# Weight slabs interleaved on the host and read with a column stride as the stationary operand, one step per weight matrix; product variants and tail matmuls removed

A Trainium2 kernel in Tile, reviewed for correctness before it was run.

## The reference

~~~python
import jax, jax.numpy as jnp
from jax import lax
import numpy as np
D_MODEL = 2048
BATCH = 1
SEQ = 256
DEPTH = 1
CHUNK = 64
D_RNN = 2048
LRU_BLOCKS = 8
LRU_BLOCK_W = D_RNN // LRU_BLOCKS
LRU_C = 8.0
CONV_A_WIDTH = 4
D_CONV = 2048
CONV_B_WIDTH = 3
D_FF = 4 * D_MODEL
EPS = 1e-6
SPLIT_SIZES = (D_RNN, D_RNN, D_CONV, D_CONV, D_CONV, D_MODEL, D_MODEL)
SPLIT_POINTS = tuple(int(v) for v in np.cumsum(SPLIT_SIZES)[:-1])
N_IN = int(sum(SPLIT_SIZES))
kernel_name = "hybrid_rglru_shortconv_gated_trunk"
def _rmsnorm(x, g):
    xf = x.astype(jnp.float32)
    y = xf * lax.rsqrt(jnp.mean(xf * xf, axis=-1, keepdims=True) + EPS)
    return (y * g.astype(jnp.float32)).astype(x.dtype)
def _causal_dwconv(x, w):
    k, c = w.shape
    return lax.conv_general_dilated(
        x, w[:, None, :].astype(x.dtype), window_strides=(1,), padding=[(k - 1, 0)],
        dimension_numbers=("NWC", "WIO", "NWC"), feature_group_count=c)
def _lru_combine(left, right):
    a_l, b_l = left
    a_r, b_r = right
    return a_l * a_r, a_r * b_l + b_r
def _rg_lru(x, wr, br, wi, bi, lam):
    bsz, s, c = x.shape
    xb = x.reshape(bsz, s, LRU_BLOCKS, LRU_BLOCK_W)
    r = jax.nn.sigmoid(jnp.einsum("bsnh,nhk->bsnk", xb, wr) + br).reshape(bsz, s, c)
    i = jax.nn.sigmoid(jnp.einsum("bsnh,nhk->bsnk", xb, wi) + bi).reshape(bsz, s, c)
    log_a = -LRU_C * r.astype(jnp.float32) * jax.nn.softplus(-lam.astype(jnp.float32))
    a = jnp.exp(log_a)
    mult = jnp.sqrt(-jnp.expm1(2.0 * log_a))
    b = mult * (i * x).astype(jnp.float32)
    _, h = lax.associative_scan(_lru_combine, (a, b), axis=1)
    return h.astype(x.dtype)
def _layer(x, g1, w_in, b_in, conv_a_w, conv_a_b, lru_wr, lru_br, lru_wi, lru_bi, lru_lam,
           conv_b_w, w_pa, w_pb, w_o, g2, w_mlp1, w_mlp2):
    h = _rmsnorm(x, g1)
    z = jnp.einsum("bsd,dn->bsn", h, w_in) + b_in
    xa, ya, cb, cc, cx, ga, gb = jnp.split(z, SPLIT_POINTS, axis=-1)
    xa = _causal_dwconv(xa, conv_a_w) + conv_a_b
    xa = _rg_lru(xa, lru_wr, lru_br, lru_wi, lru_bi, lru_lam)
    out_a = jnp.einsum("bsc,cd->bsd", xa * jax.nn.gelu(ya), w_pa)
    out_b = jnp.einsum("bsc,cd->bsd", cb * _causal_dwconv(cc * cx, conv_b_w), w_pb)
    merged = jax.nn.sigmoid(ga) * out_a + jax.nn.sigmoid(gb) * out_b
    x = x + jnp.einsum("bsd,de->bse", merged, w_o)
    h2 = _rmsnorm(x, g2)
    u = jnp.square(jax.nn.relu(jnp.einsum("bsd,df->bsf", h2, w_mlp1)))
    return x + jnp.einsum("bsf,fd->bsd", u, w_mlp2)
def setup_inputs(seed: int = 0) -> dict:
    key = jax.random.key(seed)
    ks = jax.random.split(key, 24)
    f32 = jnp.float32
    L = DEPTH
    def nrm(k, shape, scale):
        return jax.random.normal(k, shape, f32) * scale
    u = jax.random.uniform(ks[10], (L, D_RNN), f32, minval=0.9, maxval=0.999)
    p = u ** (1.0 / LRU_C)
    lru_lam = jnp.log(p) - jnp.log1p(-p)
    return {
        "x": nrm(ks[0], (BATCH, SEQ, D_MODEL), 1.0),
        "norm1_g": 1.0 + nrm(ks[1], (L, D_MODEL), 0.02),
        "w_in": nrm(ks[2], (L, D_MODEL, N_IN), D_MODEL ** -0.5),
        "b_in": nrm(ks[3], (L, N_IN), 0.02),
        "conv_a_w": nrm(ks[4], (L, CONV_A_WIDTH, D_RNN), CONV_A_WIDTH ** -0.5),
        "conv_a_b": nrm(ks[5], (L, D_RNN), 0.02),
        "lru_wr": nrm(ks[6], (L, LRU_BLOCKS, LRU_BLOCK_W, LRU_BLOCK_W), LRU_BLOCK_W ** -0.5),
        "lru_br": nrm(ks[7], (L, LRU_BLOCKS, LRU_BLOCK_W), 0.02),
        "lru_wi": nrm(ks[8], (L, LRU_BLOCKS, LRU_BLOCK_W, LRU_BLOCK_W), LRU_BLOCK_W ** -0.5),
        "lru_bi": nrm(ks[9], (L, LRU_BLOCKS, LRU_BLOCK_W), 0.02),
        "lru_lam": lru_lam,
        "conv_b_w": nrm(ks[11], (L, CONV_B_WIDTH, D_CONV), CONV_B_WIDTH ** -0.5),
        "w_pa": nrm(ks[12], (L, D_RNN, D_MODEL), D_RNN ** -0.5),
        "w_pb": nrm(ks[13], (L, D_CONV, D_MODEL), D_CONV ** -0.5),
        "w_o": nrm(ks[14], (L, D_MODEL, D_MODEL), D_MODEL ** -0.5),
        "norm2_g": 1.0 + nrm(ks[15], (L, D_MODEL), 0.02),
        "w_mlp1": nrm(ks[16], (L, D_MODEL, D_FF), D_MODEL ** -0.5),
        "w_mlp2": nrm(ks[17], (L, D_FF, D_MODEL), D_FF ** -0.5),
        "final_g": 1.0 + nrm(ks[18], (D_MODEL,), 0.02),
    }
def reference(x, norm1_g, w_in, b_in, conv_a_w, conv_a_b, lru_wr, lru_br, lru_wi, lru_bi,
              lru_lam, conv_b_w, w_pa, w_pb, w_o, norm2_g, w_mlp1, w_mlp2, final_g):
    for l in range(DEPTH):
        x = _layer(x, norm1_g[l], w_in[l], b_in[l], conv_a_w[l], conv_a_b[l], lru_wr[l], lru_br[l],
                   lru_wi[l], lru_bi[l], lru_lam[l], conv_b_w[l], w_pa[l], w_pb[l], w_o[l],
                   norm2_g[l], w_mlp1[l], w_mlp2[l])
    return _rmsnorm(x, final_g)
_drawn_inputs = setup_inputs
def setup_inputs(seed=0):
    import zlib
    import numpy as np
    out = dict(_drawn_inputs(seed))
    spreads = {}
    factors = {'norm1_g': 2.891,
     'lru_br': 64.0,
     'lru_bi': 64.0,
     'norm2_g': 11.921,
     'final_g': 8.073,
     'b_in': 3.78,
     'conv_a_b': 8.0}
    for name, (base, spread) in spreads.items():
        noise = np.random.default_rng([zlib.crc32(name.encode()), seed]).standard_normal(out[name].shape)
        drawn = base * np.exp(spread * noise) if base else spread * noise
        out[name] = __import__('jax').numpy.asarray(drawn.astype(out[name].dtype))
    for name, factor in factors.items():
        out[name] = (out[name] * factor).astype(out[name].dtype)
    return out
~~~

## The kernel before

This version passed the check below.

~~~python
from contextlib import ExitStack
import numpy as np
import concourse.bass as bass
import concourse.tile as tile
from concourse import mybir
from concourse._compat import with_exitstack
F32 = mybir.dt.float32
F32R = mybir.dt.float32r
AF = mybir.ActivationFunctionType
ALU = mybir.AluOpType
P = 128
S = 256
D = 2048
NT = D // P
NB = 8
DFF = 8192
NF = DFF // P
HALF = 8
EPS = 1e-6
LOOK = 3
AHEAD = 300
WAKE = 9
SPLIT = 18
PARAMS = [("g1", NT), ("g2", NT), ("gf", NT), ("b_in", 7 * NT), ("ca_w", 4 * NT), ("ca_b", NT),
          ("br", NT), ("bi", NT), ("lam", NT), ("cb_w", 3 * NT), ("eye", P)]
OFF = {}
_n = 0
for _name, _w in PARAMS:
    OFF[_name] = _n
    _n += _w
NPAR = _n
Z_XA, Z_YA, Z_CB, Z_CC, Z_CX, Z_GA, Z_GB = (i * NT for i in range(7))
class Weights:
    def __init__(self, tc, raw_pool, hi_pool, lo_pool, slabs):
        self.tc, self.nc, self.slabs = tc, tc.nc, slabs
        self.raw_pool, self.hi_pool, self.lo_pool = raw_pool, hi_pool, lo_pool
        self.made = []
        self.at = 0
    def split(self, hi, lo, raw):
        with self.tc.high_priority(AHEAD):
            self.nc.scalar.copy(hi, raw)
            self.nc.vector.tensor_tensor(lo, raw, hi.bitcast(F32), ALU.subtract)
    def make(self):
        i = len(self.made) % (LOOK + 1)
        raw = self.raw_pool.tile([P, HALF * P], F32, name="raw")
        hi = self.hi_pool.tile([P, HALF * P], F32R, name="whi%d" % i)
        lo = self.lo_pool.tile([P, HALF * P], F32R, name="wlo%d" % i)
        if len(self.made) < LOOK:
            self.hi_pool.tile([P, 8], F32, name="hgap%d" % i)
            self.lo_pool.tile([P, 8], F32, name="lgap%d" % i)
        self.nc.sync.dma_start(raw, self.slabs[len(self.made)])
        self.split(hi, lo, raw)
        self.made.append((hi, lo))
    def ahead(self, n):
        while len(self.made) < min(len(self.slabs), self.at + n):
            self.make()
    def take(self):
        self.ahead(1 + LOOK)
        got = self.made[self.at]
        self.made[self.at] = None
        self.at += 1
        return got
@with_exitstack
def trunk(ctx: ExitStack, tc: tile.TileContext, xT, xt, par, w_in, w_lru, w_pa, w_pb, w_o, w_1, w_2, out):
    nc = tc.nc
    big = ctx.enter_context(tc.tile_pool(name="big", bufs=1))
    keep = ctx.enter_context(tc.tile_pool(name="keep", bufs=1))
    rawp = ctx.enter_context(tc.tile_pool(name="rawp", bufs=4))
    hip = ctx.enter_context(tc.tile_pool(name="hip", bufs=1))
    lop = ctx.enter_context(tc.tile_pool(name="lop", bufs=1))
    wk = ctx.enter_context(tc.tile_pool(name="wk", bufs=3))
    psz = ctx.enter_context(tc.tile_pool(name="psz", bufs=6, space=bass.MemoryType.PSUM))
    psl = ctx.enter_context(tc.tile_pool(name="psl", bufs=2, space=bass.MemoryType.PSUM))
    def gap(pool, n, name):
        pool.tile([P, n // 4], F32, name=name)
    def moving(i):
        return big.tile([P, NT, 2, S], F32R, name="big%d" % i)
    slabs = []
    def unit(w, j, nh):
        for c in range(nh):
            slabs.append(w[j, c])
    for g in range(NB):
        for z in (Z_XA, Z_YA, Z_CB, Z_CC, Z_CX):
            if g > 0 or z not in (Z_XA, Z_YA):
                unit(w_in, z + 2 * g, 2)
                unit(w_in, z + 2 * g + 1, 2)
        slabs.append(w_lru[g])
    for j in range(NT):
        unit(w_in, Z_GA + j, 2)
        unit(w_in, Z_GB + j, 2)
        unit(w_pb, j, 2)
        unit(w_pa, j, 2)
    for j in range(NT):
        unit(w_o, j, 2)
    for h in range(2):
        for j in range(NF // 2):
            unit(w_1, h * (NF // 2) + j, 2)
        for j in range(NT):
            for c in range(4):
                slabs.append(w_2[j, h * 4 + c])
    W = Weights(tc, rawp, hip, lop, slabs)
    x = keep.tile([P, NT, S], F32, name="x")
    pr = keep.tile([P, NPAR], F32, name="pr")
    eye = pr[:, OFF["eye"]:OFF["eye"] + P]
    def pc(name, j):
        return pr[:, OFF[name] + j:OFF[name] + j + 1]
    def split(dst, src):
        nc.scalar.copy(dst[:, 0, :], src)
        nc.vector.tensor_tensor(dst[:, 1, :], src, dst[:, 0, :].bitcast(F32), ALU.subtract)
    def scaled_split(dst, src, g):
        nc.scalar.activation(dst[:, 0, :], src, AF.Copy, scale=g)
        nc.vector.scalar_tensor_tensor(dst[:, 1, :], src, g, dst[:, 0, :].bitcast(F32), ALU.mult, ALU.subtract)
    ones = keep.tile([P, P], F32, name="ones")
    nc.gpsimd.memset(ones, 1.0)
    rs1 = keep.tile([P, 1, S], F32, name="rs")
    rs = rs1[:, 0, :]
    eps = keep.tile([P, 1], F32, name="eps")
    nc.vector.memset(eps, EPS)
    sink = keep.tile([P, 1], F32, name="sink")
    keep.tile([P, 104], F32, name="space")
    nc.scalar.copy(sink, eps)
    ssq = keep.tile([P, S], F32, name="ssq")
    def total(parts):
        ps = psl.tile([P, 512], F32, name="psl")
        for i, sq in enumerate(parts):
            nc.tensor.matmul(ps[:, :S], ones, sq, start=i == 0, stop=i == len(parts) - 1)
        return ps[:, :S]
    def rsqrt(dst, parts):
        ps = total(parts)
        y = wk.tile([P, S], F32, name="t")
        nc.scalar.activation(y, ps, AF.Sqrt, scale=1.0 / D, bias=eps)
        m = wk.tile([P, S], F32, name="low")
        nc.vector.tensor_scalar(m, ps, 1.0 / D, EPS, ALU.mult, ALU.add)
        nc.vector.reciprocal(y, y)
        nc.vector.tensor_tensor(m, m, y, ALU.mult)
        nc.vector.scalar_tensor_tensor(m, m, -0.5, y, ALU.mult, ALU.mult)
        nc.vector.scalar_tensor_tensor(dst, m, 1.5, y, ALU.add, ALU.mult)
    xg = moving(0)
    gap(big, 128, "bgap0")
    awake = psl.tile([P, 512], F32, name="psl")
    for _ in range(WAKE):
        nc.tensor.matmul(awake[:, :P], ones, ones, start=True, stop=True)
    def load_x(k0, n):
        nc.sync.dma_start(x[:, k0:k0 + n, :], xT[:, k0:k0 + n, :])
        if k0 == 0:
            nc.sync.dma_start(pr[:, :NT], par[:, :NT])
        with tc.high_priority(AHEAD):
            for k in range(k0, k0 + n):
                scaled_split(xg[:, k], x[:, k, :], pc("g1", k))
    fhi = big.tile([P, NT // 2, 4, 2 * P], F32R, name="big1")
    gap(big, 128, "bgap1")
    flo = big.tile([P, NT // 2, 4, 2 * P], F32R, name="big2")
    for i in range(NT // 2):
        load_x(2 * i, 2)
        c, o = divmod(i, HALF // 2)
        raw = rawp.tile([P, 4, 2 * P], F32, name="raw")
        for q, z in enumerate((Z_XA, Z_YA)):
            nc.sync.dma_start(raw[:, 2 * q:2 * q + 2, :],
                              w_in[z:z + 2, c, :, o * 2 * P:(o + 1) * 2 * P].rearrange("m p n -> p m n"))
            if i == 0:
                W.split(fhi[:, i, 2 * q:2 * q + 2], flo[:, i, 2 * q:2 * q + 2], raw[:, 2 * q:2 * q + 2])
        if i:
            W.split(fhi[:, i], flo[:, i], raw)
    W.ahead(LOOK)
    places = ExitStack()
    w1 = places.enter_context(tc.tile_pool(name="w1", bufs=1))
    acc = keep.tile([P, 2, 4], F32, name="acc")
    for i, n in enumerate(("xc", "gy", "cb", "cc", "gate0", "gate1", "q", "v")):
        h, q = divmod(i, 4)
        part = w1.tile([P, 2, S], F32, name=n)
        nc.sync.dma_start(part, xt[h, :, q * 512:(q + 1) * 512])
        nc.scalar.activation(part, part, AF.Square, accum_out=acc[:, h, q:q + 1])
    nc.sync.dma_start(pr[:, NT:], par[:, NT:])
    def squares(src, j):
        if j == 0:
            nc.scalar.activation(ssq, src, AF.Square)
        else:
            sq = wk.tile([P, S], F32, name="s")
            nc.scalar.activation(sq, src, AF.Square)
            nc.vector.tensor_tensor(ssq, ssq, sq, ALU.add)
    lam = pr[:, OFF["lam"]:OFF["lam"] + NT]
    s4 = keep.tile([P, NT], F32, name="s4")
    sg = keep.tile([P, NT], F32, name="sg")
    sd = keep.tile([P, NT], F32, name="sd")
    s2 = keep.tile([P, NT], F32, name="s2")
    def decay():
        nc.scalar.activation(s2, lam, AF.Abs)
        nc.scalar.activation(sg, s2, AF.Sigmoid, scale=-1.0)
        nc.vector.tensor_scalar(sd, sg, -1.0, 2.0, ALU.mult, ALU.add)
        nc.vector.reciprocal(sd, sd)
        nc.vector.tensor_tensor(sg, sg, sd, ALU.mult)
        nc.vector.tensor_tensor(s2, sg, sg, ALU.mult)
        nc.vector.tensor_scalar(sd, s2, 1.0 / 17, 1.0 / 15, ALU.mult, ALU.add)
        for n in (13, 11, 9, 7, 5, 3, 1):
            nc.vector.tensor_tensor(sd, sd, s2, ALU.mult)
            nc.vector.tensor_scalar(sd, sd, 1.0 / n, None, ALU.add)
        nc.vector.tensor_tensor(sd, sd, sg, ALU.mult)
        nc.vector.tensor_scalar(s2, lam, -1.0, 0.0, ALU.mult, ALU.max)
        nc.vector.scalar_tensor_tensor(s2, sd, 2.0, s2, ALU.mult, ALU.add)
        nc.vector.tensor_scalar(s4, s2, -4.0, None, ALU.mult)
    def product(acts, k0, nh, side=1, turned=False):
        ps = psz.tile([P, 2, S], F32, name="psz")
        n = nh * HALF
        for c in range(nh):
            hi, lo = W.take()
            for k in range(HALF):
                a = acts(k0 + c * HALF + k)
                i = c * HALF + k
                b = slice(k * P, (k + 1) * P)
                if turned and 0 < i < n - 1:
                    nc.tensor.matmul(ps[:, side, :], lo[:, b], a[:, 0, :], start=False, stop=False)
                    nc.tensor.matmul(ps, hi[:, b], a, start=False, stop=False)
                else:
                    nc.tensor.matmul(ps, hi[:, b], a, start=i == 0, stop=False)
                    nc.tensor.matmul(ps[:, side, :], lo[:, b], a[:, 0, :], start=False, stop=i == n - 1)
        return ps
    def added(ps):
        low = wk.tile([P, S], F32, name="low")
        nc.scalar.copy(low, ps[:, 1, :])
        t = wk.tile([P, S], F32, name="t")
        nc.vector.tensor_tensor(t, ps[:, 0, :], low, ALU.add)
        return t
    def z_done(ps, j, dst, func):
        t = added(ps)
        nc.vector.tensor_tensor(t, t, rs, ALU.mult)
        nc.scalar.activation(dst, t, func, bias=pc("b_in", j))
    def z_product():
        return product(lambda k: xg[:, k], 0, 2)
    def z_tile(j, dst, func):
        z_done(z_product(), j, dst, func)
    def first_four():
        four = [psz.tile([P, 2, S], F32, name="psz") for _ in range(4)]
        for k in range(NT):
            c = slice(k % 2 * P, (k % 2 + 1) * P)
            for m in range(4):
                hi, lo = fhi[:, k // 2, m, c], flo[:, k // 2, m, c]
                nc.tensor.matmul(four[m], hi, xg[:, k], start=k == 0, stop=False)
                nc.tensor.matmul(four[m][:, 1, :], lo, xg[:, k, 0, :], start=False, stop=k == NT - 1)
        return four
    early = first_four()
    def first_norm():
        r = keep.tile([P, 2], F32, name="r")
        y = keep.tile([P, 2], F32, name="y")
        m = keep.tile([P, 2], F32, name="m")
        nc.vector.tensor_reduce(r, acc, mybir.AxisListType.X, ALU.add)
        nc.vector.tensor_scalar(r, r, 1.0 / D, EPS, ALU.mult, ALU.add)
        nc.scalar.activation(y, r, AF.Sqrt)
        nc.vector.reciprocal(y, y)
        nc.vector.tensor_tensor(m, r, y, ALU.mult)
        nc.vector.scalar_tensor_tensor(m, m, -0.5, y, ALU.mult, ALU.mult)
        nc.vector.scalar_tensor_tensor(m, m, 1.5, y, ALU.add, ALU.mult)
        ps = psl.tile([P, 512], F32, name="psl")
        for h in range(2):
            nc.tensor.matmul(ps[:, h * P:(h + 1) * P], m[:, h:h + 1].broadcast_to([P, P]), eye, start=True, stop=True)
        return nc.scalar.copy(rs, ps[:, :S]).ins
    ua = moving(1)
    ub = moving(2)
    with places:
        scaled = first_norm()
        def z_early(m, j, dst, func):
            with tc.issue_after(scaled):
                z_done(early[m], j, dst, func)
        for g in range(NB):
            xa = w1.tile([P, 2, S + 3], F32, name="xa")
            xc = w1.tile([P, 2, S], F32, name="xc")
            xs = w1.tile([P, 2, 2, S], F32R, name="xs")
            for m in range(2):
                j = 2 * g + m
                nc.gpsimd.memset(xa[:, m, 0:3], 0.0)
                if g == 0:
                    z_early(m, Z_XA + j, xa[:, m, 3:], AF.Identity)
                else:
                    z_tile(Z_XA + j, xa[:, m, 3:], AF.Identity)
                c = xc[:, m, :]
                nc.vector.tensor_scalar(c, xa[:, m, 3:], pc("ca_w", 3 * NT + j), pc("ca_b", j), ALU.mult, ALU.add)
                for tap in (2, 1, 0):
                    nc.vector.scalar_tensor_tensor(c, xa[:, m, tap:tap + S], pc("ca_w", tap * NT + j), c, ALU.mult, ALU.add)
                split(xs[:, m], c)
            gy = w1.tile([P, 2, S], F32, name="gy")
            for m in range(2):
                if g == 0:
                    z_early(2 + m, Z_YA + m, gy[:, m, :], AF.Gelu_apprx_tanh)
                else:
                    z_tile(Z_YA + 2 * g + m, gy[:, m, :], AF.Gelu_apprx_tanh)
            cb = w1.tile([P, 2, S], F32, name="cb")
            cc = w1.tile([P, 2, S], F32, name="cc")
            cx = w1.tile([P, 2, S + 2], F32, name="cx")
            for m in range(2):
                z_tile(Z_CB + 2 * g + m, cb[:, m, :], AF.Identity)
            for m in range(2):
                z_tile(Z_CC + 2 * g + m, cc[:, m, :], AF.Identity)
            for m in range(2):
                j = 2 * g + m
                nc.gpsimd.memset(cx[:, m, 0:2], 0.0)
                z_tile(Z_CX + j, cx[:, m, 2:], AF.Identity)
                nc.vector.tensor_tensor(cx[:, m, 2:], cx[:, m, 2:], cc[:, m, :], ALU.mult)
                c = cc[:, m, :]
                nc.vector.tensor_scalar(c, cx[:, m, 2:], pc("cb_w", 2 * NT + j), None, ALU.mult)
                for tap in (1, 0):
                    nc.vector.scalar_tensor_tensor(c, cx[:, m, tap:tap + S], pc("cb_w", tap * NT + j), c, ALU.mult, ALU.add)
                nc.vector.tensor_tensor(c, c, cb[:, m, :], ALU.mult)
                split(ub[:, j], c)
            if g == 0:
                with tc.issue_after(scaled):
                    decay()
            hi, lo = W.take()
            gates = []
            for q in range(2):
                ps = psl.tile([P, 2, S], F32, name="psl")
                for m in range(2):
                    for k in range(2):
                        o = ((q * 2 + k) * 2 + m) * P
                        nc.tensor.matmul(ps[:, m, :], hi[:, o:o + P], xs[:, k, 0, :], start=k == 0, stop=False)
                        nc.tensor.matmul(ps[:, m, :], hi[:, o:o + P], xs[:, k, 1, :], start=False, stop=False)
                        nc.tensor.matmul(ps[:, m, :], lo[:, o:o + P], xs[:, k, 0, :], start=False, stop=k == 1)
                t = w1.tile([P, 2, S], F32, name="gate%d" % q)
                for m in range(2):
                    nc.scalar.activation(t[:, m, :], ps[:, m, :], AF.Sigmoid, bias=pc("br" if q == 0 else "bi", 2 * g + m))
                gates.append(t)
            r, i = gates
            for m in range(2):
                nc.scalar.activation(r[:, m, :], r[:, m, :], AF.Tanh, scale=s4[:, 2 * g + m:2 * g + m + 1])
            q = w1.tile([P, 2, S], F32, name="q")
            nc.vector.tensor_scalar(q, r, -1.0, 1.0, ALU.mult, ALU.add)
            nc.vector.reciprocal(q, q)
            v = w1.tile([P, 2, S], F32, name="v")
            nc.vector.tensor_scalar(v, r, -1.0, 1e-30, ALU.mult, ALU.max)
            rt = w1.tile([P, 2, S], F32, name="rt")
            nc.scalar.activation(rt, v, AF.Sqrt)
            nc.vector.scalar_tensor_tensor(r, r, 1.0, q, ALU.add, ALU.mult)
            nc.vector.tensor_tensor(q, q, i, ALU.mult)
            nc.vector.tensor_tensor(q, q, xc, ALU.mult)
            nc.vector.scalar_tensor_tensor(q, rt, 2.0, q, ALU.mult, ALU.mult)
            for m in range(2):
                nc.vector.tensor_tensor_scan(v[:, m, :], r[:, m, :], q[:, m, :], 0.0, ALU.mult, ALU.add)
            nc.vector.tensor_tensor(v, v, gy, ALU.mult)
            for m in range(2):
                split(ua[:, 2 * g + m], v[:, m, :])
    big2 = ctx.enter_context(tc.tile_pool(name="big2", bufs=1, reuse_waits="tile"))
    big2.tile([P, 24], F32, name="space2")
    mg = big2.tile([P, NT, 2, S], F32R, name="mg")
    for j in range(NT):
        sa = wk.tile([P, S], F32, name="s")
        sb = wk.tile([P, S], F32, name="s")
        z_tile(Z_GA + j, sa, AF.Sigmoid)
        z_tile(Z_GB + j, sb, AF.Sigmoid)
        tb = added(product(lambda k: ub[:, k], 0, 2))
        nc.vector.tensor_tensor(sb, sb, tb, ALU.mult)
        ta = added(product(lambda k: ua[:, k], 0, 2))
        nc.vector.tensor_tensor(sa, sa, ta, ALU.mult)
        nc.vector.tensor_tensor(sa, sa, sb, ALU.add)
        split(mg[:, j], sa)
    xh = moving(0)
    for j in range(NT):
        t = added(product(lambda k: mg[:, k], 0, 2))
        nc.vector.tensor_tensor(x[:, j, :], x[:, j, :], t, ALU.add)
        scaled_split(xh[:, j], x[:, j, :], pc("g2", j))
        squares(x[:, j, :], j)
    for h in range(2):
        u = [big2.tile([P, NT, 2, S], F32R, name="mg") if h == 1 and c == 0 else moving(c + 1) for c in range(2)]
        for f in range(NF // 2):
            t = added(product(lambda k: xh[:, k], 0, 2, side=1 - h))
            v = wk.tile([P, S], F32, name="s")
            nc.vector.scalar_tensor_tensor(v, t, 0.0, t, ALU.max, ALU.mult)
            if h == 1:
                nc.vector.tensor_tensor(v, v, rs, ALU.mult)
            split(u[f // NT][:, f % NT], v)
            if h == 0 and f == 0:
                nc.vector.tensor_scalar(rs, total([ssq]), 1.0 / D, EPS, ALU.mult, ALU.add)
                nc.vector.reciprocal(rs, rs)
        for j in range(NT - h):
            t = added(product(lambda k: u[k // NT][:, k % NT], 0, 4, turned=h == 0 and j % 2 == 1))
            if h == 0:
                nc.vector.tensor_tensor(t, t, rs, ALU.mult)
            nc.vector.tensor_tensor(x[:, j, :], x[:, j, :], t, ALU.add)
            if h == 1:
                squares(x[:, j, :], j)
                if j == NT - 2:
                    nc.scalar.activation(sink, ssq[:, 0:1], AF.Sqrt)
                nc.scalar.activation(x[:, j, :], x[:, j, :], AF.Copy, scale=pc("gf", j))
    bf4 = wk.tile([P, 512], mybir.dt.bfloat16, name="s")
    bf = bf4[:, :P]
    nc.gpsimd.memset(bf4, 1.0)
    w = [W.take() for _ in range(4)]
    nk = 4 * HALF
    def rows(k0, k1, c, between=()):
        ps = psz.tile([P, 2, S], F32, name="psz")
        for k in range(k0, k1):
            if k in between:
                between[k]()
            hi, lo = w[k // HALF]
            a = u[k // NT][:, k % NT, :, c]
            b = slice(k % HALF * P, (k % HALF + 1) * P)
            nc.tensor.matmul(ps[:, :, c], hi[:, b], a, start=k == k0, stop=False)
            nc.tensor.matmul(ps[:, 1, c], lo[:, b], a[:, 0, :], start=False, stop=k == k1 - 1)
        return ps
    def half(th):
        return slice(th * P, (th + 1) * P)
    def squared(th, ps):
        xl = x[:, NT - 1, half(th)]
        nc.vector.tensor_tensor(xl, ps[:, 1, half(th)], xl, ALU.add)
        done = nc.vector.tensor_tensor(xl, ps[:, 0, half(th)], xl, ALU.add).ins
        sq = wk.tile([P, S], F32, name="s")
        nc.scalar.activation(sq[:, :P], xl, AF.Square)
        nc.scalar.activation(xl, xl, AF.Copy, scale=pc("gf", NT - 1))
        return sq, done
    def begin(th):
        col = psl.tile([P, 512], F32, name="psl")
        nc.tensor.matmul(col[:, 0:1], ssq[:, half(th)], ones[:, 0:1], start=True, stop=False)
        return col
    def scale(th, col, sq):
        nc.tensor.matmul(col[:, 0:1], sq[:, :P], ones[:, 0:1], start=False, stop=True)
        r, y, m = (keep.tile([P, 1], F32, name="%s%d" % (n, th)) for n in ("cr", "cy", "cm"))
        nc.scalar.activation(y, col[:, 0:1], AF.Sqrt, scale=1.0 / D, bias=eps)
        nc.vector.tensor_scalar(r, col[:, 0:1], 1.0 / D, EPS, ALU.mult, ALU.add)
        nc.vector.reciprocal(y, y)
        nc.vector.tensor_tensor(m, r, y, ALU.mult)
        nc.vector.scalar_tensor_tensor(m, m, -0.5, y, ALU.mult, ALU.mult)
        return m, nc.vector.scalar_tensor_tensor(m, m, 1.5, y, ALU.add, ALU.mult).ins
    def spread(m):
        by = psl.tile([P, 1, 512], F32, name="psl")
        nc.tensor.matmul(by[:, 0, :P], m.broadcast_to([P, P]), eye, start=True, stop=True)
        return by[:, :, :P]
    def store(th, by, at, parts, queues):
        for i, n in enumerate(parts):
            xp = x[:, at:at + n, half(th)]
            done = nc.vector.tensor_tensor(xp, xp, by.broadcast_to([P, n, P]), ALU.mult).ins
            queues[i % len(queues)].dma_start(out[th, :, at:at + n, :], xp)
            at += n
        return done
    k0 = nk - SPLIT
    got = []
    t = added(rows(0, k0, slice(0, S)))
    nc.vector.tensor_tensor(x[:, NT - 1, :], x[:, NT - 1, :], t, ALU.add)
    sq0, _ = squared(0, rows(k0, nk, half(0), {nk - 6: lambda: got.append(begin(0))}))
    sq1, done = squared(1, rows(k0, nk, half(1), {
        k0 + 4: lambda: got.append(begin(1)), k0 + 8: lambda: got.append(scale(0, got[0], sq0)),
        nk - 2: lambda: got.append(spread(got[2][0]))}))
    with tc.issue_after(done):
        store(0, got[3], 0, (4, 4), (nc.sync,))
    m, done = scale(1, got[1], sq1)
    with tc.issue_after(done):
        store(0, got[3], 8, (4,), (nc.sync,))
    by = spread(m)
    with tc.issue_after(store(1, by, 0, (2,), (nc.scalar,))):
        store(0, got[3], 12, (4,), (nc.sync,))
    store(1, by, 2, (5, 5, 4), (nc.sync, nc.scalar))
    hi = w[3][0]
    still = psl.tile([P, 512], F32, name="psl")
    for cols, moved in ((128, u[1][:, 3]), (32, u[1][:, 3]), (128, hi[:, 0:512].rearrange("p (a b) -> p a b", a=2)),
                        (128, u[1][:, 3, 0:1, 0:1].broadcast_to([P, 2, S])), (0, None)):
        for i in range(4):
            if cols:
                nc.tensor.matmul(still[:cols, :], hi[:, i * P:i * P + cols], moved, start=True, stop=True)
            else:
                nc.tensor.matmul(still, bf, bf[:, 0:1].broadcast_to([P, 512]) if i > 1 else bf4, start=True, stop=True)
def _slabs(w):
    k, n = w.shape
    w = w.reshape(k // (HALF * P), HALF, P, n // P, P)
    return np.ascontiguousarray(w.transpose(3, 0, 2, 1, 4)).reshape(n // P, k // (HALF * P), P, HALF * P)
def _cols(v):
    return np.asarray(v).reshape(-1, P).T
def kernel(x, norm1_g, w_in, b_in, conv_a_w, conv_a_b, lru_wr, lru_br, lru_wi, lru_bi, lru_lam,
           conv_b_w, w_pa, w_pb, w_o, norm2_g, w_mlp1, w_mlp2, final_g):
    import concourse.bacc as bacc
    from concourse.bass_utils import run_bass_kernel_spmd
    x = np.asarray(x)
    lru = np.stack([np.asarray(lru_wr)[0], np.asarray(lru_wi)[0]], 1)
    lru = lru.reshape(NB, 2, 2, P, 2, P).transpose(0, 3, 1, 2, 4, 5)
    arrays = {
        "xT": np.ascontiguousarray(x[0].T.reshape(NT, P, S).transpose(1, 0, 2)),
        "xt": np.ascontiguousarray(x[0].reshape(2, P, D)),
        "par": np.ascontiguousarray(np.concatenate([_cols(v) for v in (
            norm1_g, norm2_g, final_g, b_in, conv_a_w, conv_a_b, lru_br, lru_bi, lru_lam, conv_b_w, np.eye(P, dtype=np.float32))], 1)),
        "w_in_s": _slabs(np.asarray(w_in)[0]),
        "w_lru_s": np.ascontiguousarray(lru).reshape(NB, P, HALF * P),
        "w_pa_s": _slabs(np.asarray(w_pa)[0]),
        "w_pb_s": _slabs(np.asarray(w_pb)[0]),
        "w_o_s": _slabs(np.asarray(w_o)[0]),
        "w_1_s": _slabs(np.asarray(w_mlp1)[0]),
        "w_2_s": _slabs(np.asarray(w_mlp2)[0]),
    }
    nc = bacc.Bacc("TRN2", target_bir_lowering=False, num_devices=1)
    args = [nc.dram_tensor(n, a.shape, mybir.dt.from_np(a.dtype), kind="ExternalInput").ap() for n, a in arrays.items()]
    args.append(nc.dram_tensor("outT", (2, P, NT, P), F32, kind="ExternalOutput").ap())
    with tile.TileContext(nc) as tc:
        trunk(tc, *args)
    r = run_bass_kernel_spmd(nc, [arrays], core_ids=[0])
    got = r.results[0]["outT"]
    return np.ascontiguousarray(got.transpose(0, 3, 2, 1)).reshape(1, S, D)
~~~

## The change

Each weight slab of eight 128-column tiles is laid out on the host so that `step` consecutive contraction tiles are interleaved column by column. The kernel then takes a tile with a strided slice, `columns(k, step)`, in place of a contiguous run, and the step is chosen per matrix in `STEP`. The `side` and `turned` variants of `product` and the unused matmuls after the last store are dropped, so that every product runs in one form. The results are meant to stay the same, because only the placement of weights inside a slab changes.

~~~diff
--- before.py
+++ after.py
@@ -20,8 +20,9 @@
 LOOK = 3
 AHEAD = 300
 WAKE = 9
 SPLIT = 18
+STEP = {"w_in": 2, "w_pa": 8, "w_pb": 4, "w_o": 8, "w_1": 4, "w_2": 2}
 PARAMS = [("g1", NT), ("g2", NT), ("gf", NT), ("b_in", 7 * NT), ("ca_w", 4 * NT), ("ca_b", NT),
           ("br", NT), ("bi", NT), ("lam", NT), ("cb_w", 3 * NT), ("eye", P)]
 OFF = {}
 _n = 0
@@ -197,23 +198,22 @@
         nc.vector.tensor_tensor(sd, sd, sg, ALU.mult)
         nc.vector.tensor_scalar(s2, lam, -1.0, 0.0, ALU.mult, ALU.max)
         nc.vector.scalar_tensor_tensor(s2, sd, 2.0, s2, ALU.mult, ALU.add)
         nc.vector.tensor_scalar(s4, s2, -4.0, None, ALU.mult)
-    def product(acts, k0, nh, side=1, turned=False):
+    def columns(k, step):
+        b = k // step * step * P + k % step
+        return slice(b, b + (P - 1) * step + 1, step)
+    def product(acts, k0, nh, step):
         ps = psz.tile([P, 2, S], F32, name="psz")
         n = nh * HALF
         for c in range(nh):
             hi, lo = W.take()
             for k in range(HALF):
                 a = acts(k0 + c * HALF + k)
                 i = c * HALF + k
-                b = slice(k * P, (k + 1) * P)
-                if turned and 0 < i < n - 1:
-                    nc.tensor.matmul(ps[:, side, :], lo[:, b], a[:, 0, :], start=False, stop=False)
-                    nc.tensor.matmul(ps, hi[:, b], a, start=False, stop=False)
-                else:
-                    nc.tensor.matmul(ps, hi[:, b], a, start=i == 0, stop=False)
-                    nc.tensor.matmul(ps[:, side, :], lo[:, b], a[:, 0, :], start=False, stop=i == n - 1)
+                b = columns(k, step)
+                nc.tensor.matmul(ps, hi[:, b], a, start=i == 0, stop=False)
+                nc.tensor.matmul(ps[:, 1, :], lo[:, b], a[:, 0, :], start=False, stop=i == n - 1)
         return ps
     def added(ps):
         low = wk.tile([P, S], F32, name="low")
         nc.scalar.copy(low, ps[:, 1, :])
@@ -224,15 +224,15 @@
         t = added(ps)
         nc.vector.tensor_tensor(t, t, rs, ALU.mult)
         nc.scalar.activation(dst, t, func, bias=pc("b_in", j))
     def z_product():
-        return product(lambda k: xg[:, k], 0, 2)
+        return product(lambda k: xg[:, k], 0, 2, STEP["w_in"])
     def z_tile(j, dst, func):
         z_done(z_product(), j, dst, func)
     def first_four():
         four = [psz.tile([P, 2, S], F32, name="psz") for _ in range(4)]
         for k in range(NT):
-            c = slice(k % 2 * P, (k % 2 + 1) * P)
+            c = columns(k % 2, STEP["w_in"])
             for m in range(4):
                 hi, lo = fhi[:, k // 2, m, c], flo[:, k // 2, m, c]
                 nc.tensor.matmul(four[m], hi, xg[:, k], start=k == 0, stop=False)
                 nc.tensor.matmul(four[m][:, 1, :], lo, xg[:, k, 0, :], start=False, stop=k == NT - 1)
@@ -343,24 +343,24 @@
         sa = wk.tile([P, S], F32, name="s")
         sb = wk.tile([P, S], F32, name="s")
         z_tile(Z_GA + j, sa, AF.Sigmoid)
         z_tile(Z_GB + j, sb, AF.Sigmoid)
-        tb = added(product(lambda k: ub[:, k], 0, 2))
+        tb = added(product(lambda k: ub[:, k], 0, 2, STEP["w_pb"]))
         nc.vector.tensor_tensor(sb, sb, tb, ALU.mult)
-        ta = added(product(lambda k: ua[:, k], 0, 2))
+        ta = added(product(lambda k: ua[:, k], 0, 2, STEP["w_pa"]))
         nc.vector.tensor_tensor(sa, sa, ta, ALU.mult)
         nc.vector.tensor_tensor(sa, sa, sb, ALU.add)
         split(mg[:, j], sa)
     xh = moving(0)
     for j in range(NT):
-        t = added(product(lambda k: mg[:, k], 0, 2))
+        t = added(product(lambda k: mg[:, k], 0, 2, STEP["w_o"]))
         nc.vector.tensor_tensor(x[:, j, :], x[:, j, :], t, ALU.add)
         scaled_split(xh[:, j], x[:, j, :], pc("g2", j))
         squares(x[:, j, :], j)
     for h in range(2):
         u = [big2.tile([P, NT, 2, S], F32R, name="mg") if h == 1 and c == 0 else moving(c + 1) for c in range(2)]
         for f in range(NF // 2):
-            t = added(product(lambda k: xh[:, k], 0, 2, side=1 - h))
+            t = added(product(lambda k: xh[:, k], 0, 2, STEP["w_1"]))
             v = wk.tile([P, S], F32, name="s")
             nc.vector.scalar_tensor_tensor(v, t, 0.0, t, ALU.max, ALU.mult)
             if h == 1:
                 nc.vector.tensor_tensor(v, v, rs, ALU.mult)
@@ -368,20 +368,17 @@
             if h == 0 and f == 0:
                 nc.vector.tensor_scalar(rs, total([ssq]), 1.0 / D, EPS, ALU.mult, ALU.add)
                 nc.vector.reciprocal(rs, rs)
         for j in range(NT - h):
-            t = added(product(lambda k: u[k // NT][:, k % NT], 0, 4, turned=h == 0 and j % 2 == 1))
+            t = added(product(lambda k: u[k // NT][:, k % NT], 0, 4, STEP["w_2"]))
             if h == 0:
                 nc.vector.tensor_tensor(t, t, rs, ALU.mult)
             nc.vector.tensor_tensor(x[:, j, :], x[:, j, :], t, ALU.add)
             if h == 1:
                 squares(x[:, j, :], j)
                 if j == NT - 2:
                     nc.scalar.activation(sink, ssq[:, 0:1], AF.Sqrt)
                 nc.scalar.activation(x[:, j, :], x[:, j, :], AF.Copy, scale=pc("gf", j))
-    bf4 = wk.tile([P, 512], mybir.dt.bfloat16, name="s")
-    bf = bf4[:, :P]
-    nc.gpsimd.memset(bf4, 1.0)
     w = [W.take() for _ in range(4)]
     nk = 4 * HALF
     def rows(k0, k1, c, between=()):
         ps = psz.tile([P, 2, S], F32, name="psz")
@@ -389,9 +386,9 @@
             if k in between:
                 between[k]()
             hi, lo = w[k // HALF]
             a = u[k // NT][:, k % NT, :, c]
-            b = slice(k % HALF * P, (k % HALF + 1) * P)
+            b = columns(k % HALF, STEP["w_2"])
             nc.tensor.matmul(ps[:, :, c], hi[:, b], a, start=k == k0, stop=False)
             nc.tensor.matmul(ps[:, 1, c], lo[:, b], a[:, 0, :], start=False, stop=k == k1 - 1)
         return ps
     def half(th):
@@ -444,21 +441,12 @@
     by = spread(m)
     with tc.issue_after(store(1, by, 0, (2,), (nc.scalar,))):
         store(0, got[3], 12, (4,), (nc.sync,))
     store(1, by, 2, (5, 5, 4), (nc.sync, nc.scalar))
-    hi = w[3][0]
-    still = psl.tile([P, 512], F32, name="psl")
-    for cols, moved in ((128, u[1][:, 3]), (32, u[1][:, 3]), (128, hi[:, 0:512].rearrange("p (a b) -> p a b", a=2)),
-                        (128, u[1][:, 3, 0:1, 0:1].broadcast_to([P, 2, S])), (0, None)):
-        for i in range(4):
-            if cols:
-                nc.tensor.matmul(still[:cols, :], hi[:, i * P:i * P + cols], moved, start=True, stop=True)
-            else:
-                nc.tensor.matmul(still, bf, bf[:, 0:1].broadcast_to([P, 512]) if i > 1 else bf4, start=True, stop=True)
-def _slabs(w):
+def _slabs(w, step):
     k, n = w.shape
-    w = w.reshape(k // (HALF * P), HALF, P, n // P, P)
-    return np.ascontiguousarray(w.transpose(3, 0, 2, 1, 4)).reshape(n // P, k // (HALF * P), P, HALF * P)
+    w = w.reshape(k // (HALF * P), HALF // step, step, P, n // P, P)
+    return np.ascontiguousarray(w.transpose(4, 0, 3, 1, 5, 2)).reshape(n // P, k // (HALF * P), P, HALF * P)
 def _cols(v):
     return np.asarray(v).reshape(-1, P).T
 def kernel(x, norm1_g, w_in, b_in, conv_a_w, conv_a_b, lru_wr, lru_br, lru_wi, lru_bi, lru_lam,
            conv_b_w, w_pa, w_pb, w_o, norm2_g, w_mlp1, w_mlp2, final_g):
@@ -471,15 +459,15 @@
         "xT": np.ascontiguousarray(x[0].T.reshape(NT, P, S).transpose(1, 0, 2)),
         "xt": np.ascontiguousarray(x[0].reshape(2, P, D)),
         "par": np.ascontiguousarray(np.concatenate([_cols(v) for v in (
             norm1_g, norm2_g, final_g, b_in, conv_a_w, conv_a_b, lru_br, lru_bi, lru_lam, conv_b_w, np.eye(P, dtype=np.float32))], 1)),
-        "w_in_s": _slabs(np.asarray(w_in)[0]),
+        "w_in_s": _slabs(np.asarray(w_in)[0], STEP["w_in"]),
         "w_lru_s": np.ascontiguousarray(lru).reshape(NB, P, HALF * P),
-        "w_pa_s": _slabs(np.asarray(w_pa)[0]),
-        "w_pb_s": _slabs(np.asarray(w_pb)[0]),
-        "w_o_s": _slabs(np.asarray(w_o)[0]),
-        "w_1_s": _slabs(np.asarray(w_mlp1)[0]),
-        "w_2_s": _slabs(np.asarray(w_mlp2)[0]),
+        "w_pa_s": _slabs(np.asarray(w_pa)[0], STEP["w_pa"]),
+        "w_pb_s": _slabs(np.asarray(w_pb)[0], STEP["w_pb"]),
+        "w_o_s": _slabs(np.asarray(w_o)[0], STEP["w_o"]),
+        "w_1_s": _slabs(np.asarray(w_mlp1)[0], STEP["w_1"]),
+        "w_2_s": _slabs(np.asarray(w_mlp2)[0], STEP["w_2"]),
     }
     nc = bacc.Bacc("TRN2", target_bir_lowering=False, num_devices=1)
     args = [nc.dram_tensor(n, a.shape, mybir.dt.from_np(a.dtype), kind="ExternalInput").ap() for n, a in arrays.items()]
     args.append(nc.dram_tensor("outT", (2, P, NT, P), F32, kind="ExternalOutput").ap())
~~~

## The check

The check is the build for the chip, then a run in the instruction-level simulator with its race detector on. The run must end, and the outputs must be finite and agree with the reference within bounds. The ways it can end:

A. it passes
B. a data race: two accesses to the same memory (SBUF, PSUM or DRAM) that nothing orders, a PSUM bank conflict among them
C. a semaphore race: a wait that different increments can meet, or an increment or clear that is not ordered with a wait and can change what the wait sees
D. deadlock or hang: instructions wait on each other for ever, whether the build finds the cycle, the simulator stops, or the run times out
E. NaN or inf turns up in an output or on the way
F. wrong values: finite, but they differ from the reference by more than the check allows
G. a read of memory that was never written or still holds another tile's data, or an access out of bounds
H. the build refuses the kernel: no space, an operand or instruction that the hardware rules do not allow, or a check of the builder such as low-precision accumulation
I. the chip stops the program with an error

## The review, before the run

**Host layout against device slice (highest risk).** `_slabs` reshapes to (chunk, group, s, p, block, col) and transposes with `(4, 0, 3, 1, 5, 2)`. The free index inside a slab is therefore `group*P*step + col*step + s`, with tile k = group*step + s.
- `columns` starts at `k // step * step * P + k % step` and steps by `step`, which is the same formula.
- Step 2, k=5: start 513, last 767; the host puts group 2, s=1 at 512 + 2n + 1.
- Step 4, k=6: start 514, last 1022; the host gives 512 + 4n + 2.
- Step 8, k=3: start 3, last 1019; the host gives 8n + 3.
- The largest stop is 1024, for k=7 at every step. It equals the slab width, so no slice leaves the tile, and each yields 128 columns.
- Steps 2, 4 and 8 all divide `HALF` = 8, so the reshape is exact.

**The early path.** `first_four` does not use whole slabs. It loads `w_in[z:z+2, c, :, o * 2 * P:(o + 1) * 2 * P]`, which is 256 columns. With step 2 one interleaved group is exactly 256 columns, so piece `o` is group `o` and holds tiles 2i and 2i+1. `columns(k % 2, 2)` gives `0:255:2` or `1:256:2`, 128 elements each. Steps 4 or 8 for `w_in` would break this, but the table has 2.

**Matching steps to slabs.** The slab list orders GA, GB, `w_pb`, `w_pa` per j. The loop takes GA and GB with the `w_in` step, then `ub` with `w_pb` (4), then `ua` with `w_pa` (8). `w_o`, `w_1` and `w_2` match, and the tail's `rows` uses `STEP["w_2"]`. `w_lru` keeps its old host layout and its contiguous slices. No call still passes `side` or `turned`.

**PSUM.** Each product opens with `nc.tensor.matmul(ps, hi[:, b], a, start=i == 0, ...)` over all 512 columns of one bank, then adds `lo` into side 1. The Trainium skill's "PSUM — Partial Sum Buffer" says a first matmul clears the whole bank's bits in its quadrants. Only one group is open per bank here, so nothing is lost. `added` sums both sides, so dropping side 0 for `h == 1` does not change the mathematics. Dropping `turned` only reorders fp32 additions.

**Slots and ordering.** `raw`, `whi*` and `wlo*` keep their sizes, tags and order, and the split is elementwise, so it does not care about the interleave. Reads of `hi` and `lo` stay inside the same tiles, so Tile's dependencies still cover them.
- Removing `bf4` frees one of three `s` slots in `wk`; `sq0` and `sq1` have more room.
- Removing `still` drops the last `psl` request. The remaining order is column 0, column 1, spread 0, spread 1 on two slots, as before.
- No later line uses `bf`, `still` or the tail's `hi`.
- There are no hand-written semaphores, and the `issue_after` edges are unchanged.

**Uninitialised reads.** Every slab column is loaded and split before use. The strided views together cover the same 1024 columns.

**Numerics.** The hi/lo decomposition and dtypes are untouched, and values per tile are identical.

**Least trust: legality of a strided float32r stationary operand.** The step is 2, 4 or 8 elements, at most 32 bytes, in the last free dimension; the partition dimension still steps one row. The skill's "TensorE: Matmul & The Clock Gate" allows fast weight load a column step from -1,023 to 1,024 elements, so strided weights are an expected form. Start offsets are whole fp32 elements, so alignment holds. The previous version built with a zero-step float32r moving operand (`u[1][:, 3, 0:1, 0:1].broadcast_to([P, 2, S])`), so float32r matmuls do not demand unit steps on that side. A builder rule on the stationary side, or a stepped slice counted differently when its stop is not a multiple of the step, is the remaining doubt. Speed may change, but the check does not measure it.

A 0.90, B 0.01, C 0.005, D 0.01, E 0.005, F 0.02, G 0.01, H 0.035, I 0.005

Forecast: A.

## The result

The version passed the check. It also gave the right result on a Trainium2 chip.

## Why

Apart from the dropped variants and tail matmuls, the change only moves weights inside a slab, so the values hold as long as the host layout and every device slice use the same formula. They do. The host line `w.transpose(4, 0, 3, 1, 5, 2)` leaves the free order (group, column, s), so column n of tile k = group*step + s lies at `group*P*step + n*step + s`. The device line `b = k // step * step * P + k % step` with step `step` reads those positions. For step 4, tile 6 starts at 514 and ends at 1022; for step 8, tile 7 starts at 7 and ends at 1023. Each slice has 128 columns, and all stay inside the 1024 of a slab.

With the old host order kept, a strided slice would have gathered columns from several tiles. The values would have been finite and wrong (not run).

**The early four tiles.** `first_four` reads 256-column pieces cut by `o * 2 * P:(o + 1) * 2 * P`. One group at step 2 is 256 columns, so a piece is exactly tiles 2i and 2i+1, and `columns(k % 2, STEP["w_in"])` picks the even or the odd columns. With `"w_in": 4` a group would be 512 columns. A piece would then hold half the columns of four tiles, and the slice `0:509:4` would run past the piece (not run). A step of at most 2 is a condition of this path.

**The tail.** For `h == 1` the last output tile goes through `rows`, not through `product`. It was changed as well: `b = columns(k % HALF, STEP["w_2"])`. Had it kept `k % HALF * P`, each operand would have mixed 64 columns of two tiles. Output tile 15 would have been wrong, and through `sq0` and `sq1` the final norm of every channel too (not run).

**One step per matrix.** The slab list gives GA, GB, `w_pb`, `w_pa` for each j, and the loop takes GA, GB, `STEP["w_pb"]`, `STEP["w_pa"]` in that order. Swapping the two keys in those calls alone would have fed the right slab through the wrong slice. `w_lru` kept its layout on the host and its contiguous `hi[:, o:o + P]` in the kernel.

**Accumulation.** Every product still begins with `nc.tensor.matmul(ps, hi[:, b], a, start=i == 0, stop=False)`, which covers both sides of the bank, before any `lo` matmul adds to side 1. `added` sums the two sides, so dropping `side` and `turned` changes only which partial sum takes the small terms and in what order.

**Slots.** Sizes and tags of `raw`, `whi*` and `wlo*` are unchanged. The removed `bf4` shared the tag `s` with tiles of 256 fp32; its 512 bf16 values take the same 1024 bytes, so the slot size stays. `still` was the last user of `psl`, with no reader.

**Legality.** The strided float32r stationary operand was the only new kind of operand. The build and both runs settle it for steps of 2, 4 and 8.

No run with a part left out is shown, so the slips above rest on index arithmetic. The evidence does not show whether the stride changes the speed, nor how far the outputs moved from those of the earlier version.

## On a chip

A simulator pass alone would leave open how the PE's weight load treats a stepped float32r operand, but the reported run on a Trainium2 chip gave the right result, which closes that for these steps. Whether the weight load becomes faster or slower remains open: nothing shown times it.

## The review in hindsight

The forecast was right. The deciding step was writing the host's free index as `group*P*step + col*step + s` and finding the same expression in `columns`, then applying it separately to the two paths that bypass `product`: the 256-column pieces of `first_four` and the tail's `rows`.

The doubt about a stepped stationary operand was rated at a few percent and left to the build, which accepted it. The support offered for it was indirect. The zero-step operand of the earlier version was a moving operand, and the skill's column-step range belongs to fast weight load, which that page limits to inputs that are not FP32; it does not say how float32r counts. Neither line alone proved the new form legal.

The review said that removing `bf4` frees room in `wk` but did not count its bytes against the other `s` tiles. They are equal, so nothing depended on it.

## What to carry to other kernels

When a weight layout changes on the host, write the flat index of one element from the reshape and transpose, and compare it with the device slice for several tiles, the last one included. Then list every reader of that array and check each: partial loads and special tail paths can bypass the common routine. A partial load from which whole tiles are sliced must cover whole interleave groups, which can tie the step to the size of the load. If the step differs per matrix, match the order of the slabs to the order of the calls.
